# Layer boundary of a two-layer block: early splitting of the last down-projection weights, and a later residual store and sum of squares

A Trainium2 kernel in Tile, reviewed for correctness before it was run.

## The reference

~~~python
import jax, jax.numpy as jnp
from jax import lax
import numpy as np
D_MODEL = 1024
BATCH = 1
SEQ = 512
DEPTH = 2
HEAD_DIM = 64
FOX_HEADS = 8
NSA_HEADS = 8
NSA_KV_HEADS = 2
NSA_GROUP = NSA_HEADS // NSA_KV_HEADS
CMP_BLOCK = 32
CMP_STRIDE = 16
CMP_HIDDEN = 4 * HEAD_DIM
SEL_BLOCK = 64
SEL_TOPK = 16
WINDOW = 512
Q_BLOCK = 128
ROPE_THETA = 500000.0
ROPE_DIM = HEAD_DIM // 4
D_FF = 4 * D_MODEL
RMS_EPS = 1e-6
FORGET_BIAS_INIT = 3.0
FORCE_SCORE = 1e6
NEG_BIG = -1e30
FOX_W = FOX_HEADS * HEAD_DIM
NSA_W = NSA_HEADS * HEAD_DIM
KV_W = NSA_KV_HEADS * HEAD_DIM
SPLITS = (FOX_W, FOX_W, FOX_W, FOX_HEADS, NSA_W, 6 * KV_W, 3 * NSA_HEADS, D_MODEL, D_MODEL)
D_IN = sum(SPLITS)
kernel_name = 'hybrid_fox_nsa_block'
def rmsnorm(x, g):
    xf = x.astype(jnp.float32)
    y = xf * lax.rsqrt(jnp.mean(xf * xf, axis=-1, keepdims=True) + RMS_EPS)
    return (y * g.astype(jnp.float32)).astype(x.dtype)
def partial_rope(t, pos):
    half = ROPE_DIM // 2
    inv = ROPE_THETA ** (-jnp.arange(half, dtype=jnp.float32) / half)
    ang = pos.astype(jnp.float32)[:, None] * inv[None, :]
    cos, sin = jnp.cos(ang), jnp.sin(ang)
    x1 = t[..., :half].astype(jnp.float32)
    x2 = t[..., half:ROPE_DIM].astype(jnp.float32)
    rot = jnp.concatenate([x1 * cos - x2 * sin, x2 * cos + x1 * sin], axis=-1)
    return jnp.concatenate([rot.astype(t.dtype), t[..., ROPE_DIM:]], axis=-1)
def to_heads(t, n):
    B, T, _ = t.shape
    return t.reshape(B, T, n, HEAD_DIM).transpose(0, 2, 1, 3)
def from_heads(o):
    B, H, T, dh = o.shape
    return o.transpose(0, 2, 1, 3).reshape(B, T, H * dh)
def n_cmp_blocks(T):
    return (T - CMP_BLOCK) // CMP_STRIDE + 1
def cmp_end_positions(T):
    return jnp.arange(n_cmp_blocks(T)) * CMP_STRIDE + CMP_BLOCK - 1
def cmp_to_sel_matrix(T):
    nc, n_sel = n_cmp_blocks(T), T // SEL_BLOCK
    cs = np.arange(nc) * CMP_STRIDE
    ce = cs + CMP_BLOCK
    ss = np.arange(n_sel) * SEL_BLOCK
    se = ss + SEL_BLOCK
    ov = np.clip(np.minimum(ce[:, None], se[None, :]) - np.maximum(cs[:, None], ss[None, :]), 0, None)
    return (ov / CMP_BLOCK).astype(np.float32)
def fox_attention(q, k, v, log_f):
    B, H, T, dh = q.shape
    c = jnp.cumsum(log_f, axis=-1)
    nb = T // Q_BLOCK
    qb = q.reshape(B, H, nb, Q_BLOCK, dh).transpose(2, 0, 1, 3, 4)
    cb = c.reshape(B, H, nb, Q_BLOCK).transpose(2, 0, 1, 3)
    kpos = jnp.arange(T)
    scale = HEAD_DIM ** -0.5
    def block(args):
        i, qi, ci = args
        qpos = i * Q_BLOCK + jnp.arange(Q_BLOCK)
        s = jnp.einsum('bhqd,bhkd->bhqk', qi, k, preferred_element_type=jnp.float32) * scale
        s = s + ci[..., :, None] - c[..., None, :]
        s = jnp.where(kpos[None, :] <= qpos[:, None], s, -jnp.inf)
        p = jax.nn.softmax(s, axis=-1)
        return jnp.einsum('bhqk,bhkd->bhqd', p.astype(v.dtype), v)
    out = lax.map(block, (jnp.arange(nb), qb, cb))
    return out.transpose(1, 2, 0, 3, 4).reshape(B, H, T, dh)
def compress_blocks(t, pos_emb, w1, b1, w2, b2):
    B, G, T, dh = t.shape
    nc = n_cmp_blocks(T)
    idx = np.arange(nc)[:, None] * CMP_STRIDE + np.arange(CMP_BLOCK)[None, :]
    blocks = t[:, :, idx, :] + pos_emb
    flat = blocks.reshape(B, G, nc, CMP_BLOCK * dh)
    return jax.nn.gelu(flat @ w1 + b1) @ w2 + b2
def nsa_attention(q, kc, vc, ks, vs, kw, vw):
    B, G, R, T, dh = q.shape
    n_sel = T // SEL_BLOCK
    top = min(SEL_TOPK, n_sel)
    nb = T // Q_BLOCK
    scale = HEAD_DIM ** -0.5
    cmp_end = cmp_end_positions(T)
    sel_map = jnp.asarray(cmp_to_sel_matrix(T))
    ks_blocks = ks.reshape(B, G, n_sel, SEL_BLOCK, dh)
    vs_blocks = vs.reshape(B, G, n_sel, SEL_BLOCK, dh)
    pad = ((0, 0), (0, 0), (WINDOW, 0), (0, 0))
    kw_pad = jnp.pad(kw, pad)
    vw_pad = jnp.pad(vw, pad)
    gather = jax.vmap(jax.vmap(lambda blocks, ix: blocks[ix]))
    qb = q.reshape(B, G, R, nb, Q_BLOCK, dh).transpose(3, 0, 1, 2, 4, 5)
    sel_ids = jnp.arange(n_sel)
    blk_start = sel_ids * SEL_BLOCK
    def block(args):
        i, qi = args
        q0 = i * Q_BLOCK
        qpos = q0 + jnp.arange(Q_BLOCK)
        s = jnp.einsum('bgrqd,bgnd->bgrqn', qi, kc, preferred_element_type=jnp.float32) * scale
        valid_c = cmp_end[None, :] <= qpos[:, None]
        p_c = jax.nn.softmax(jnp.where(valid_c, s, NEG_BIG), axis=-1) * valid_c
        o_c = jnp.einsum('bgrqn,bgnd->bgrqd', p_c.astype(vc.dtype), vc)
        imp = jnp.einsum('bgrqn,ns->bgqs', p_c, sel_map)
        future = blk_start[None, :] > qpos[:, None]
        forced = (sel_ids[None, :] == (qpos // SEL_BLOCK)[:, None]) | (sel_ids[None, :] == 0)
        imp = jnp.where(future, -1.0, jnp.where(forced, FORCE_SCORE, imp))
        _, idx = lax.top_k(imp, top)
        kg = gather(ks_blocks, idx).reshape(B, G, Q_BLOCK, top * SEL_BLOCK, dh)
        vg = gather(vs_blocks, idx).reshape(B, G, Q_BLOCK, top * SEL_BLOCK, dh)
        kpos = (idx[..., None] * SEL_BLOCK + jnp.arange(SEL_BLOCK)).reshape(B, G, Q_BLOCK, top * SEL_BLOCK)
        valid_s = kpos <= qpos[None, None, :, None]
        s = jnp.einsum('bgrqd,bgqkd->bgrqk', qi, kg, preferred_element_type=jnp.float32) * scale
        p_s = jax.nn.softmax(jnp.where(valid_s[:, :, None], s, -jnp.inf), axis=-1)
        o_s = jnp.einsum('bgrqk,bgqkd->bgrqd', p_s.astype(vg.dtype), vg)
        kwin = lax.dynamic_slice_in_dim(kw_pad, q0, WINDOW + Q_BLOCK, axis=2)
        vwin = lax.dynamic_slice_in_dim(vw_pad, q0, WINDOW + Q_BLOCK, axis=2)
        kpos_w = q0 - WINDOW + jnp.arange(WINDOW + Q_BLOCK)
        diff = qpos[:, None] - kpos_w[None, :]
        valid_w = (kpos_w[None, :] >= 0) & (diff >= 0) & (diff < WINDOW)
        s = jnp.einsum('bgrqd,bgkd->bgrqk', qi, kwin, preferred_element_type=jnp.float32) * scale
        p_w = jax.nn.softmax(jnp.where(valid_w, s, -jnp.inf), axis=-1)
        o_w = jnp.einsum('bgrqk,bgkd->bgrqd', p_w.astype(vwin.dtype), vwin)
        return o_c, o_s, o_w
    o_c, o_s, o_w = lax.map(block, (jnp.arange(nb), qb))
    unblock = lambda o: o.transpose(1, 2, 3, 0, 4, 5).reshape(B, G, R, T, dh)
    return unblock(o_c), unblock(o_s), unblock(o_w)
def hybrid_layer(x, norm_mix, w_in, b_forget, cmp_pos, cmp_w1, cmp_b1, cmp_w2, cmp_b2,
                 w_o_fox, w_o_nsa, w_out, norm_mlp, w_up, w_down):
    B, T, _ = x.shape
    h = rmsnorm(x, norm_mix)
    proj = h @ w_in
    q_a, k_a, v_a, f_a, q_b, kv_b, g_b, gate_a, gate_b = jnp.split(
        proj, np.cumsum(SPLITS)[:-1].tolist(), axis=-1)
    log_f = jax.nn.log_sigmoid((f_a + b_forget).astype(jnp.float32)).transpose(0, 2, 1)
    o_a = fox_attention(to_heads(q_a, FOX_HEADS), to_heads(k_a, FOX_HEADS), to_heads(v_a, FOX_HEADS), log_f)
    y_a = from_heads(o_a) @ w_o_fox
    pos = jnp.arange(T)
    q_n = partial_rope(to_heads(q_b, NSA_HEADS), pos).reshape(B, NSA_KV_HEADS, NSA_GROUP, T, HEAD_DIM)
    kc, vc, ks, vs, kw, vw = [to_heads(t, NSA_KV_HEADS) for t in jnp.split(kv_b, 6, axis=-1)]
    kc = compress_blocks(kc, cmp_pos[0], cmp_w1[0], cmp_b1[0], cmp_w2[0], cmp_b2[0])
    kc = partial_rope(kc, cmp_end_positions(T))
    vc = compress_blocks(vc, cmp_pos[1], cmp_w1[1], cmp_b1[1], cmp_w2[1], cmp_b2[1])
    ks = partial_rope(ks, pos)
    kw = partial_rope(kw, pos)
    o_c, o_s, o_w = nsa_attention(q_n, kc, vc, ks, vs, kw, vw)
    g = jax.nn.sigmoid(g_b).reshape(B, T, NSA_HEADS, 3).transpose(0, 2, 1, 3)
    g = g.reshape(B, NSA_KV_HEADS, NSA_GROUP, T, 3)
    o_n = g[..., 0:1] * o_c + g[..., 1:2] * o_s + g[..., 2:3] * o_w
    y_b = from_heads(o_n.reshape(B, NSA_HEADS, T, HEAD_DIM)) @ w_o_nsa
    mixed = jax.nn.sigmoid(gate_a) * y_a + jax.nn.sigmoid(gate_b) * y_b
    x = x + mixed @ w_out
    h = rmsnorm(x, norm_mlp)
    return x + jnp.square(jax.nn.relu(h @ w_up)) @ w_down
def setup_inputs(seed: int = 0) -> dict:
    key = jax.random.key(seed)
    ks = jax.random.split(key, 17)
    f32 = jnp.float32
    nrm = lambda k, shape, fan_in: jax.random.normal(k, shape, f32) * fan_in ** -0.5
    return {
        'x': jax.random.normal(ks[0], (BATCH, SEQ, D_MODEL), f32),
        'norm_mix': 1.0 + 0.02 * jax.random.normal(ks[1], (DEPTH, D_MODEL), f32),
        'w_in': nrm(ks[2], (DEPTH, D_MODEL, D_IN), D_MODEL),
        'b_forget': FORGET_BIAS_INIT + 0.1 * jax.random.normal(ks[3], (DEPTH, FOX_HEADS), f32),
        'cmp_pos': 0.02 * jax.random.normal(ks[4], (DEPTH, 2, CMP_BLOCK, HEAD_DIM), f32),
        'cmp_w1': nrm(ks[5], (DEPTH, 2, CMP_BLOCK * HEAD_DIM, CMP_HIDDEN), CMP_BLOCK * HEAD_DIM),
        'cmp_b1': 0.02 * jax.random.normal(ks[6], (DEPTH, 2, CMP_HIDDEN), f32),
        'cmp_w2': nrm(ks[7], (DEPTH, 2, CMP_HIDDEN, HEAD_DIM), CMP_HIDDEN),
        'cmp_b2': 0.02 * jax.random.normal(ks[8], (DEPTH, 2, HEAD_DIM), f32),
        'w_o_fox': nrm(ks[9], (DEPTH, FOX_W, D_MODEL), FOX_W),
        'w_o_nsa': nrm(ks[10], (DEPTH, NSA_W, D_MODEL), NSA_W),
        'w_out': nrm(ks[11], (DEPTH, D_MODEL, D_MODEL), D_MODEL),
        'norm_mlp': 1.0 + 0.02 * jax.random.normal(ks[12], (DEPTH, D_MODEL), f32),
        'w_up': nrm(ks[13], (DEPTH, D_MODEL, D_FF), D_MODEL),
        'w_down': 0.5 * nrm(ks[14], (DEPTH, D_FF, D_MODEL), D_FF),
        'norm_final': 1.0 + 0.02 * jax.random.normal(ks[15], (D_MODEL,), f32),
    }
def reference(x, norm_mix, w_in, b_forget, cmp_pos, cmp_w1, cmp_b1, cmp_w2, cmp_b2,
              w_o_fox, w_o_nsa, w_out, norm_mlp, w_up, w_down, norm_final):
    for l in range(DEPTH):
        x = hybrid_layer(x, norm_mix[l], w_in[l], b_forget[l], cmp_pos[l], cmp_w1[l], cmp_b1[l],
                         cmp_w2[l], cmp_b2[l], w_o_fox[l], w_o_nsa[l], w_out[l],
                         norm_mlp[l], w_up[l], w_down[l])
    return rmsnorm(x, norm_final)
_drawn_inputs = setup_inputs
def setup_inputs(seed=0):
    import zlib
    import numpy as np
    out = dict(_drawn_inputs(seed))
    spreads = {}
    factors = {'norm_mix': 6.233,
     'b_forget': 3.511,
     'cmp_pos': 8.0,
     'cmp_b1': 8.0,
     'cmp_b2': 7.141,
     'norm_mlp': 3.565,
     'norm_final': 2.855}
    for name, (base, spread) in spreads.items():
        noise = np.random.default_rng([zlib.crc32(name.encode()), seed]).standard_normal(out[name].shape)
        drawn = base * np.exp(spread * noise) if base else spread * noise
        out[name] = __import__('jax').numpy.asarray(drawn.astype(out[name].dtype))
    for name, factor in factors.items():
        out[name] = (out[name] * factor).astype(out[name].dtype)
    return out
~~~

## The kernel before

This version passed the check below.

Parts that the change does not touch are left out, as marked.

~~~python
from collections import deque
from contextlib import ExitStack
import numpy as np
import concourse.bacc as bacc
import concourse.bass as bass
import concourse.tile as tile
from concourse import mybir
from concourse.bass_utils import run_bass_kernel_spmd
F32 = mybir.dt.float32
F32R = mybir.dt.float32r
AF = mybir.ActivationFunctionType
OP = mybir.AluOpType
AX = mybir.AxisListType
L = 2
D = 1024
T = 512
KT = D // 128
NB = T // 128
HD = 64
NEG = -1e30
BIG = 3.0e38
SWAP = [8, 9, 10, 11, 12, 13, 14, 15, 0, 1, 2, 3, 4, 5, 6, 7] + list(range(16, 32))
C_QA, C_KA, C_VA, C_F, C_QB = 0, 512, 1024, 1536, 1544
C_KC, C_VC, C_KS, C_VS, C_KW, C_VW = (2056 + 128 * i for i in range(6))
C_G, C_GA, C_GB = 2824, 2848, 3872
COLS = dict(b1=4, b2k=1, pos_k=16, pos_v=16, w2k=256, w2v=128, bf=8, b2v=64)
OFF, N_SMALL = {}, 0
# ... lines 28 to 30 left out
CONST = dict(ident=128, tri=128, mask=512, cmask=128, rowv=4, ccmp=64, scmp=64)
COFF, N_CONST = {}, 0
# ... lines 33 to 66 left out
def layout(a):
    d = {}
    d["xT"] = np.ascontiguousarray(a["x"].reshape(T, D).T.reshape(KT, 128, T))
    wb, wva, wg2, wo, wout, wup, wdn, wds, w1, small = ([] for _ in range(10))
    for l in range(L):
        w = a["w_in"][l]
# ... lines 73 to 78 left out
        wb.append(col_blocks(w[:, cols]))
        wva.append(row_chunks(w[:, C_VA:C_VA + 512]))
        g2 = np.concatenate([w[:, C_VS:C_VS + 128], w[:, C_VW:C_VW + 128],
                             w[:, C_F:C_F + 8], w[:, C_G:C_G + 24]], axis=1)
# ... lines 83 to 95 left out
        if l + 1 < L:
            wd3 = kp(3072, 3)
            wdt = (wd[3840:].reshape(2, 128, 2, 4, 128).transpose(2, 1, 3, 0, 4).reshape(2, 128, 1024))
        else:
            wde = col_blocks(wd[3072:])
        w1.append(a["cmp_w1"][l].reshape(2, 8, 2, 128, 256).transpose(0, 1, 3, 2, 4))
        s = {}
        s["b1"] = a["cmp_b1"][l].reshape(2, 2, 128).transpose(2, 1, 0).reshape(128, 4)
        s["b2k"] = np.tile(a["cmp_b2"][l, 0], 2)[:, None]
# ... lines 105 to 112 left out
    st = lambda v: np.ascontiguousarray(np.stack(v), dtype=np.float32)
    d["wb"], d["wva"], d["wg2"], d["wo"] = st(wb), st(wva), st(wg2), st(wo)
    d["wout"], d["wup"], d["wdn"], d["wds"], d["w1"], d["small"] = (
        st(v) for v in (wout, wup, wdn, wds, w1, small))
# ... lines 117 to 128 left out
class Body:
    def __init__(self, ctx, tc, nc, a):
        self.tc, self.nc, self.a = tc, nc, a
        P = lambda name, bufs, **kw: ctx.enter_context(tc.tile_pool(name=name, bufs=bufs, **kw))
# ... lines 133 to 136 left out
    BUFS = dict(raw=2, wh=2, wl=2, uh=8, ul=8, oh=8, ol=8, va=4, kd=2, q2=3, vn=1, e=2, t2=12, tmp=3,
                hl=1, r=1, crs=2, sx=3, small=1, cc=1, s4=6, big=1, kcz=1, g4=2)
    def t(self, tag, shape, dt=F32, name=None):
        return self.sb.tile(shape, dt, name=name or tag, tag=tag, bufs=self.BUFS[tag])
    def p(self, tag):
        return self.ps.tile([128, 512], F32, name="ps_" + tag, tag=tag, bufs=2)
    def fetch(self):
        if self.plan and self.plan[0] is not None:
            src, n, *tag = self.plan.popleft()
            tag = tag[0] if tag else self.raws.popleft() if self.raws else "raw"
            raw = self.t(tag, [128, 1024], name="raw")
            self.nc.sync.dma_start(raw[:, :n], src)
            self.loaded.append((raw, src, n))
    def convert(self):
        nc = self.nc
        if not self.loaded:
# ... lines 153 to 155 left out
        raw, src, n = self.loaded.popleft()
        if self.spots:
            h, lo = self.spots.popleft()
        else:
            h = self.t("wh", [128, 1024], F32R)
            lo = self.t("wl", [128, 1024], F32R)
# ... lines 162 to 165 left out
    def weights(self, src, n=1024):
        if not self.split:
            self.convert()
        h, lo, s, m = self.split.popleft()
        assert str(s) == str(src) and m == n, (s, src, n)
        return h, lo
    def ahead(self):
        if not self.split:
            self.convert()
    spots = ()
    raws = deque()
    def gemm(self, ps, w, k0, xs, ks=8, start=True, stop=True):
        h, lo = w
        mm = self.nc.tensor.matmul
        for i in range(ks):
            xh, xl = xs[i]
            c = slice((k0 + i) * 128, (k0 + i + 1) * 128)
            mm(ps, h[:, c], xh, start=start and i == 0, stop=False)
            mm(ps, h[:, c], xl, start=False, stop=False)
            mm(ps, lo[:, c], xh, start=False, stop=stop and i == ks - 1)
            if i == self.LEAD:
                self.ahead()
            if i % 2 == 1:
                yield
    LEAD = 1
    def block(self, src, xs, done, tag="mm"):
        w = self.weights(src)
        ps = self.p(tag)
        yield from self.gemm(ps, w, 0, xs)
        done(ps)
    def make_u(self, x, g, k):
# ... lines 197 to 201 left out
        return h, lo
    def sumsq(self, x, acc, last=False):
        nc = self.nc
        n = x.shape[-1]
        s = self.t("tmp", [128, T], name="sq")[:, :n]
        nc.scalar.activation(s, x, AF.Square)
        if not acc:
            self.sums = 0
            return [s]
        if last == "apart":
            return acc + [s]
        self.sums += 1
        if self.sums == 6:
            self.table(AF.Sqrt, s)
        o = acc[0]
        nc.vector.tensor_tensor(o, o, s, op=OP.add)
        return [o]
    def table(self, f, after):
        self.nc.scalar.activation(self.t("s4", [128, 1], name="warm"), after[:, :1], f)
    def rstd(self, acc, tags=("O", "O"), wait=iter(()), exp=True, copy=True):
        nc = self.nc
        n = acc[0].shape[-1] // 128
        ps = self.p(tags[0])
        for b in range(n):
            for i, t in enumerate(acc):
                nc.tensor.matmul(ps[:, 2 * b:2 * b + 2], t[:, b * 128:(b + 1) * 128],
                                 self.ones2, start=i == 0, stop=i == len(acc) - 1)
        v, s, y, z = (self.t("s4", [128, NB], name=k)[:, :n] for k in "vsyz")
        nc.vector.tensor_scalar(v, ps[:, 0:2 * n:2], 1.0 / D, 1e-6, op0=OP.mult, op1=OP.add)
# ... lines 231 to 246 left out
        R = self.t("r", [128, T], name="R")[:, :128 * n]
        nc.scalar.copy(R, ps)
        return R, rc
    def token_proj(self, srcs, n, banks, u):
        mm = self.nc.tensor.matmul
        for c in range(4):
# ... lines 253 to 260 left out
            if not first:
                h, lo = self.weights(srcs[c][0], 2 * n)
                if len(srcs[0]) == 2 and c == 1:
                    self.setup()
                parts = [(h[:, j * n:(j + 1) * n], lo[:, j * n:(j + 1) * n]) for j in range(2)]
            for j in range(2):
                uh, ul = u[2 * c + j]
                h, lo = parts[j]
                first, last = c == 0 and j == 0, c == 3 and j == 1
                for b in range(NB):
                    s = slice(b * 128, (b + 1) * 128)
# ... lines 272 to 296 left out
    def k_pair(self, x, fox=None):
        hl = self.hilo(x, 1.0)
        kd = self.t("kd", [128, 2, 2, T], F32R)
        for e in range(2):
            for f in range(2):
                self.nc.sync.dma_start(kd[f * 64:(f + 1) * 64, e].bitcast(F32),
                                         hl[e * 64:(e + 1) * 64].bitcast(F32))
            if fox is not None:
                h = 2 * fox + e
                self.nc.sync.dma_start(kd[64:66, e, 1].bitcast(F32), self.CC[h:h + 33:32].bitcast(F32))
        return kd
    def q_pair(self, x, fox=False):
        hl = self.hilo(x, 0.125)
        q2 = self.t("q2", [128, 2, T], F32R)
        for e in range(2):
            for f in range(2):
                self.nc.sync.dma_start(q2[f * 64:(f + 1) * 64, e].bitcast(F32),
                                         hl[e * 64:(e + 1) * 64, f].bitcast(F32))
        if not fox:
            return q2
        qx = []
        for e in range(2):
            t = self.t(("oh", "ol")[e], [128, T], F32R, name="qx")
            self.nc.gpsimd.memset(t[64:128].bitcast(F32), 0.0)
            self.nc.gpsimd.memset(t[64:66].bitcast(F32), 1.0)
            self.nc.sync.dma_start(t[:64].bitcast(F32), hl[e * 64:(e + 1) * 64, 0].bitcast(F32))
            qx.append(t)
        return q2, qx
    def scores(self, u):
        nc = self.nc
        q, k = u["q"](), u["k"]()
        E = self.t("e", [128, 1280], name="E")
# ... lines 329 to 349 left out
        for i in range(NB):
            e = u["E"][i]
            if "gate" in u:
                nc.vector.tensor_scalar(e, e, r[:, i:i + 1], None, op0=OP.mult)
            else:
                nc.scalar.activation(e, e, AF.Copy, scale=r[:, i:i + 1])
    def transposes(self, u):
        nc = self.nc
        E = u["E"]
        u["pt"] = []
        for g in range(3):
            ps = self.p("PT")
            if g < 2:
                todo = [(i, g) for i in range(g, NB)]
            else:
                todo = [(3, 3), (2, 2), (3, 2)]
            for j, (i, b) in enumerate(todo):
                nc.tensor.transpose(ps[:, j * 128:(j + 1) * 128], E[i][:, b * 128:(b + 1) * 128], self.ident)
            n = 128 * len(todo)
            h = self.t("t2", [128, T], F32R, name="pth")
            lo = self.t("t2", [128, T], F32R, name="ptl")
# ... lines 371 to 374 left out
    def values(self, u):
# ... lines 376 to 378 left out
        O = u["O"][0]
        first = u.get("first", True)
        pt = u["pt"]
        last = u.get("last", True)
        todo = [(0, 0, 0, 512), (1, 1, 0, 384), (2, 2, 128, 256), (3, 2, 0, 128)]
        for b, g, o, n in todo:
            v = u["v"](b)
            for f in range(2):
                nc.tensor.matmul(O[:, T - n:], v, pt[g][f][:, o:o + n],
                                 start=first and b == 0 and f == 0, stop=last and b == 3 and f == 1)
            yield
        if "after" in u:
# ... lines 391 to 428 left out
    def compress(self, kc, vc, small, l):
        nc, a = self.nc, self.a
        A = []
        for x, pos in ((kc, "pos_k"), (vc, "pos_v")):
            t = [self.t("t2", [128, 8, 2, 32], name="ca") for _ in range(2)]
            v = x.rearrange("p (n j r) -> p r j n", j=8, r=2)
            for half in range(2):
# ... lines 436 to 438 left out
                for h in range(2):
                    for r in range(2):
                        copy = nc.scalar.copy if half else nc.vector.tensor_copy
                        copy(t[half][r * 64:(r + 1) * 64, :, h, :31], v[h * 64:(h + 1) * 64, r, :, half:half + 31])
                yield
            A.append(t)
        hp = self.p("O")
        loaded = deque()
        def load(c):
            for i in range(2 if c < 8 else 0):
                raw = self.t(("oh", "ol")[i], [128, T], name="w1")
                nc.sync.dma_start(raw, a["w1"][l, i, c].rearrange("p j m -> p (j m)"))
                loaded.append(raw)
        load(0)
# ... lines 453 to 482 left out
        G = self.t("tmp", [128, 4, 64], name="G")
        nc.vector.scalar_tensor_tensor(G, x3, 1.0, g, op0=OP.add, op1=OP.mult)
        G = G.rearrange("p (c i) n -> p c i n", c=2)
# ... lines 486 to 519 left out
    def cmp_probs(self, hk, q2):
        nc = self.nc
        sc = self.p("S")
        for r in range(4):
            q = q2[2 * hk + r // 2][:, r % 2]
            for f in range(2):
                nc.tensor.matmul(sc, self.kcz[:, hk, f, 96 - 32 * r:224 - 32 * r], q,
                                 start=r == 0 and f == 0, stop=r == 3 and f == 1)
        s = self.t("tmp", [128, T])
        nc.scalar.copy(s, sc)
# ... lines 530 to 568 left out
    def setup(self):
        nc, a = self.nc, self.a
        self.ct = self.cp.tile([128, N_CONST], F32, name="ct")
        nc.sync.dma_start(self.ct, a["const"])
        self.load_small(0)
        self.ident = self.const("ident")
        self.mask = self.const("mask")
        self.CC = self.cp.tile([40, T], F32R, name="CC")
        nc.vector.memset(self.CC.bitcast(F32), 0.0)
        self.kcz = self.cp.tile([128, 2, 2, 224], F32R, name="kcz")
        nc.gpsimd.memset(self.kcz.bitcast(F32), 0.0)
        self.vz = self.cp.tile([128, 2, 2, 128], F32R, name="vz")
# ... lines 581 to 596 left out
        nc.vector.scalar_tensor_tensor(p, p, 2.0, m, op0=OP.mult, op1=OP.subtract)
        ps = self.p("S")
        for b in range(NB):
            lg = p[:, b * 8:(b + 1) * 8]
            s = slice(b * 128, (b + 1) * 128)
            for k in range(b):
                nc.tensor.matmul(ps[:8, s], p[:, k * 8:(k + 1) * 8], self.ones2[:, :1].to_broadcast([128, 128]), start=k == 0, stop=False)
            nc.tensor.matmul(ps[:8, s], lg, self.const("tri"), start=b == 0, stop=True)
        nc.scalar.copy(self.CC[0:8], ps[:8])
        nc.vector.tensor_sub(self.CC[32:40], ps[:8], self.CC[0:8].bitcast(F32))
    BUFS.update(th=1, s32=5, gates=1, z=1)
    def bank(self):
        return self.p(self.turn_tag())
    def turn_tag(self):
        self.turn += 1
        return ("mm", "S", "PT", "O")[self.turn % 4]
    turn = -1
    def order(self, l):
        a = self.a
        flat = lambda ap: ap.rearrange("p k c -> p (k c)")
        wb = [flat(a["wb"][l, i]) for i in range(32)]
        for c in range(4):
            s = a["wva"][l, c]
            if l == 0 and c == 0:
                yield from ((s[:, j], 512) for j in range(2))
            else:
                yield flat(s), 1024
        yield from ((flat(a["wg2"][l, c]), 576) for c in range(4))
        for i in (0, 1, 2, 3, 8, 9, 4, 5, 6, 7, 10, 12, 13, 11):
            yield wb[i], 1024
        wo = [[flat(a["wo"][l, f, m]) for m in range(4)] for f in range(2)]
        for m in range(8):
            yield wb[16 + m], 1024
            if m % 2 == 1:
                yield wo[0][m // 2], 1024
            if m in (1, 3):
                yield wb[14 + m // 2], 1024
        yield from ((wb[24 + m], 1024) for m in range(8))
        yield from ((wo[1][m], 1024) for m in range(4))
        yield from ((flat(a["wout"][l, m]), 1024) for m in range(8))
        yield from ((flat(a["wup"][l, j]), 1024) for j in range(self.PLAIN))
        yield from ((flat(a["wdn"][l, m]), 1024) for m in range(8))
        yield None
        if l + 1 < L:
            yield from ((a["wdt"][m], 1024, "e") for m in range(2))
        else:
            yield from ((flat(a["wde"][m]), 1024, *(("e",) if m < 2 else ())) for m in range(8))
    def layer(self, l, u):
        nc, a = self.nc, self.a
        wb = a["wb"][l].rearrange("m p k c -> m p (k c)")
        va = [self.p(t) for t in ("S", "S", "PT", "PT")]
        src = [[a["wva"][l, c].rearrange("p j m -> p (j m)")] for c in range(4)]
        if l == 0:
            src[0] = [a["wva"][l, 0][:, j] for j in range(2)]
        g = self.token_proj(src, 512, va, u)
        for _ in range(6 if l else 8):
            next(g)
        self.R, self.rc = R, rc = self.rstd(self.acc, ("O", "O"), wait=g)
        if l:
            self.pinned()
        run(g)
        small = self.small
        g2 = [self.p(t) for t in ("mm", "mm", "O", "O")]
        g = self.token_proj([[a["wg2"][l, c].rearrange("p j m -> p (j m)")] for c in range(4)], 288, g2, u)
        VF = []
        for b in range(NB):
            v = self.t("va", [128, 8, 128], F32R, name="vf")
            pv = va[b].rearrange("p (h d) -> p h d", h=8)
            nc.scalar.activation(v[:, :, :64], pv, AF.Copy, scale=rc[:, b:b + 1])
            nc.vector.scalar_tensor_tensor(v[:, :, 64:], pv, rc[:, b:b + 1], v[:, :, :64].bitcast(F32),
                                           op0=OP.mult, op1=OP.subtract)
            VF.append(v)
        run(g)
        VN = self.t("vn", [128, NB, 4, 128], F32R)
        z = self.t("z", [128, NB, 8])
        th = self.t("th", [128, NB, 24])
        rch = self.t("s4", [128, NB], name="rch")
        nc.vector.tensor_scalar(rch, rc, 0.5, None, op0=OP.mult)
        for b in range(NB):
            pv = g2[b][:, :256].rearrange("p (h d) -> p h d", h=4)
            r = rc[:, b:b + 1]
            nc.vector.scalar_tensor_tensor(z[:, b], g2[b][:, 256:264], r, small[:, OFF["bf"]:OFF["bf"] + 8],
                                           op0=OP.mult, op1=OP.add)
            nc.scalar.activation(th[:, b], g2[b][:, 264:288], AF.Tanh, scale=rch[:, b:b + 1])
            nc.scalar.activation(VN[:, b, :, :64], pv, AF.Copy, scale=r)
            nc.vector.scalar_tensor_tensor(VN[:, b, :, 64:], pv, r, VN[:, b, :, :64].bitcast(F32),
                                           op0=OP.mult, op1=OP.subtract)
        self.gates = gt = self.t("gates", [128, NB, 3, 8])
        nc.vector.tensor_scalar(gt, th.rearrange("p b (h c) -> p b c h", c=3), 0.5, 0.5, op0=OP.mult, op1=OP.add)
        for b in range(NB):
            nc.vector.tensor_scalar(gt[:, b, 0], gt[:, b, 0], self.const("rowv")[:, b:b + 1], None, op0=OP.mult)
        self.CRS = self.t("crs", [128, 2, T])
        nc.sync.dma_start(self.CRS, a["rope"])
        for i in range(2):
            nc.vector.tensor_tensor(self.CRS[:, i], self.CRS[:, i], R, op=OP.mult)
        self.forget(z.rearrange("p b h -> p (b h)"))
        st = {}
        def proj(i, key, fn, tag="mm"):
            def done(ps):
                st[key] = fn(ps)
            return self.block(wb[i], u, done, tag)
        def fox_unit(h):
            p, e = divmod(h, 2)
            un = dict(q=lambda: st["qa", p][0][:, e], qx=lambda: st["qa", p][1][e], k=lambda: st["ka", p][:, e], O=[None],
                      ready=lambda: ("qa", p) in st and ("ka", p) in st,
                      v=lambda b: VF[b][:, h])
            def after():
                if e == 0:
                    st["oa", p] = self.t("tmp2", [128, T], name="o")
                self.out_half(un["O"][0], st["oa", p], e)
                if e == 1:
                    st["oa", p] = self.out_pair(st["oa", p])
            un["after"] = after
# ... lines 710 to 729 left out
        MA = [self.t("va", [128, 2, T], name="ma") for _ in range(4)]
        ya = [st["oa", p] for p in range(4)]
        def nsa_units(h):
            p, e = divmod(h, 2)
            hk, r = divmod(h, 4)
            O = [None]
# ... lines 736 to 742 left out
            q = lambda: st["qb", p][:, e]
            ready = lambda: ("qb", p) in st and "ks" in st
            a_ = dict(ready=ready, q=q, k=lambda: st["ks"][:, hk], O=O, v=lambda b: VN[:, b, hk], last=False,
                      gate=lambda: gt[:, :, 1, h])
            b_ = dict(ready=lambda: hk in self.pc and "kw" in st, q=q, k=lambda: st["kw"][:, hk], O=O, v=lambda b: VN[:, b, 2 + hk], first=False, last=False,
                      gate=lambda: gt[:, :, 2, h], after=after)
            return [a_, b_]
        def half(kind, m, w):
            xs = ya if kind == 0 else yb
            ps = self.p("mm")
            yield from self.gemm(ps, w, 4 * (m % 2), xs, ks=4)
            st["y"] = ps
        def gate_tanh(ps, tag="tmp"):
# ... lines 756 to 802 left out
        for k in range(KT):
            nc.scalar.dma_start(x[k], self.x_src[k])
        acc = []
        gm = self.gain[:, 16 * l + 8:16 * l + 16]
        u = []
        for m in range(8):
            ps = self.bank()
            w = self.weights(a["wout"][l, m].rearrange("p k c -> p (k c)"))
            run(self.gemm(ps, w, 0, mixed))
            nc.vector.tensor_add(x[m], x[m], ps)
            u.append(self.make_u(x[m], gm, m))
            acc = self.sumsq(x[m], acc, m == 7)
        return self.mlp(l, x, u, acc, gm)
    PLAIN = 8
    def mlp(self, l, x, u, acc, gm):
        nc, a = self.nc, self.a
        S = Pairs(self, l, x, gm)
        c4 = lambda: self.t("crs", [128, 2, T], name="c")
        def plain(c, out):
            hl = [(self.t("oh", [128, T], F32R), self.t("ol", [128, T], F32R)) for _ in range(2)]
            out += hl
            for _ in range(4):
                yield
            for i in range(2):
                h, lo = hl[i]
                nc.scalar.copy(h, c[:, i])
                yield
                nc.vector.tensor_tensor(lo, c[:, i], h.bitcast(F32), op=OP.subtract)
        R = None
        pend = []
        acts = []
        def act(ps, half):
            c = half[0][:, half[1]]
            nc.vector.scalar_tensor_tensor(c, ps, 0.0, R, op0=OP.max, op1=OP.mult)
            nc.scalar.activation(c, c, AF.Square)
            if half[1]:
                run(plain(half[0], acts))
        halves = []
        S.load(0)
        for j in range(self.PLAIN):
            ps = self.bank()
            w = self.weights(a["wup"][l, j].rearrange("p k c -> p (k c)"))
            run(self.gemm(ps, w, 0, u))
            if j % 2 == 0:
                c = c4()
            pend.append((ps, (c, j % 2)))
            if j == 0:
                continue
            if R is None:
                R, _ = self.rstd(acc, (self.turn_tag(), self.turn_tag()))
                prep = S.prepare(R)
            for p in pend:
                act(*p)
            pend = []
            next(prep, None)
            next(prep, None)
        def downs():
            for m in range(8):
                ps = self.bank()
                w = self.weights(a["wdn"][l, m].rearrange("p k c -> p (k c)"))
                yield from self.gemm(ps, w, 0, acts)
                nc.vector.tensor_add(x[m], x[m], ps)
                yield
        D = downs()
        chunks = [S.chunk(c, 4) for c in (1, 2)]
        if l + 1 < L:
            chunks.append(S.chunk(3, 3))
        conv = S.convert(0)
        for i in range(40):
            next(D)
            if i % 5 in (0, 4):
                for _ in range(4):
                    next(prep, None)
            if i == 32:
                S.load(1)
            if i % 5 == 2 and i > 10:
                next(conv, None)
                if i > 20:
                    next(conv, None)
        run(prep)
        run(conv)
        todo = S.todo
        up = lambda g: S.up(g, c4)
        last = []
        mark = len(nc.cur_bb.bb.instructions)
        c = up(4)
        todo.append(S.combos(c, chunks[0], 0))
        for p, g in enumerate((5, 6, 7)):
            c = up(g)
            todo.append(S.combos(c, chunks[0], p + 1))
        c = up(8)
        S.down(chunks[0])
        todo.append(S.combos(c, chunks[1], 0))
        for p, g in enumerate((9, 10, 11)):
            c = up(g)
            todo.append(S.combos(c, chunks[1], p + 1))
        c = up(12)
        S.down(chunks[1])
        if l + 1 < L:
            todo.append(S.combos(c, chunks[2], 0))
            for p, g in enumerate((13, 14)):
                c = up(g)
                todo.append(S.combos(c, chunks[2], p + 1))
            c = up(15)
            todo.append(plain(c, last))
            S.down(chunks[2])
        else:
            todo.append(plain(c, last))
            for g in (13, 14, 15):
                c = up(g)
                todo.append(plain(c, last))
        S.flush()
        self.pinned = lambda: S.pin(mark)
        u_next = []
        if l + 1 < L:
            acc = []
            self.load_small(l + 1)
            for m in range(8):
                ps = self.bank()
                if m % 4 == 0:
                    w = self.weights(a["wdt"][m // 4])
                run(self.gemm(ps, w, 2 * (m % 4), last, ks=2))
                nc.vector.tensor_add(x[m], x[m], ps)
                nc.scalar.dma_start(self.xs[m], x[m])
                for k in range(max(m - 1, 0), m) if m < 7 else (6, 7):
                    u_next.append(self.make_u(x[k], self.gain[:, 16 * l + 16:16 * l + 24], k))
            for m in range(8):
                acc = self.sumsq(x[m], acc, m == 7)
        else:
            self.pinned()
            self.last(x, last, a["wde"])
        self.acc = acc
        return u_next
    def last(self, x, acts, wdn):
        nc, a = self.nc, self.a
        n = T // 2
        spots = []
        for _ in range(2):
            t = self.t("kd", [128, 2, 1024], F32R, name="wkd")
            spots.append((t[:, 0], t[:, 1]))
        for tag in ("va", "va", "q2"):
            spots.append(tuple(self.t(tag, [128, 1024], F32R, name="w" + tag) for _ in range(2)))
        t = self.t("vn", [128, 2, 1024], F32R, name="wvn")
        spots.append((t[:, 0], t[:, 1]))
        spots = deque(spots)
        self.spots = spots
        ws = []
        xs = [[(h[:, s], lo[:, s]) for h, lo in acts] for s in (slice(0, n), slice(n, T))]
        def weigh():
            ws.append(self.weights(wdn[len(ws)].rearrange("p k c -> p (k c)")))
        def products(f, m):
            if f == 0 and m:
                weigh()
            ps = self.bank()[:, :n]
            if f == 0 and m == 0:
                weigh()
                yield from self.gemm(ps, ws[0], 0, xs[f][:7], ks=7, stop=False)
                p1 = self.bank()[:, :n]
                weigh()
                yield from self.gemm(p1, ws[1], 0, xs[f][:7], ks=7, stop=False)
                yield from self.gemm(ps, ws[0], 7, xs[f][7:], ks=1, start=False)
                add(f, 0, ps)
                yield from self.gemm(p1, ws[1], 7, xs[f][7:], ks=1, start=False)
                add(f, 1, p1)
            else:
                yield from self.gemm(ps, ws[m], 0, xs[f])
                add(f, m, ps)
        def add(f, m, ps):
            xm = x[m][:, f * n:(f + 1) * n]
            nc.vector.tensor_add(xm, xm, ps)
            acc[f] = self.sumsq(xm, acc[f], m == 7 and ("sum", "apart")[f])
            nc.scalar.activation(xm, xm, AF.Copy, scale=self.gain[:, 32 + m:33 + m])
        def out(f, wait):
            R, _ = self.rstd(acc[f], (self.turn_tag(), self.turn_tag()), wait=wait, exp=False, copy=f == 0)
            for k, w in ((0, 1), (1, 1), (2, 2), (4, 2), (6, 2)):
                y = self.t("t2", [128, 2, n], name="y")[:, :w]
                for j in range(w):
                    eng = nc.gpsimd if f == 0 and k + j in (0, 3, 5, 7) else nc.vector
                    eng.tensor_tensor(y[:, j], x[k + j][:, f * n:(f + 1) * n], R, op=OP.mult)
                nc.sync.dma_start(a["yT"][f, :, k:k + w], y)
        acc = [[], []]
        run(chain(*[products(0, m) for m in (0, 2, 3, 4, 5, 6, 7)]))
        rest = chain(*[products(1, m) for m in range(8)])
        for _ in range(6):
            next(rest)
        out(0, rest)
        run(rest)
        out(1, iter(()))
    FOX_FILL = 1.8
    NSA_FILL = 0.95
    BUFS.update(tmp2=1)
    WARM = 10
    def load_small(self, l):
        if l < L:
            self.small = self.t("small", [128, N_SMALL])
            self.nc.sync.dma_start(self.small, self.a["small"][l])
    def first_u(self, u, k):
        x = self.t("t2", [128, T], name="x")
        self.nc.sync.dma_start(x, self.a["xT"][k])
        u.append(self.make_u(x, self.gain[:, :8], k))
        self.acc = self.sumsq(x, self.acc, k == KT - 1)
    def go(self):
        nc, a = self.nc, self.a
        self.gain = self.cp.tile([128, 40], F32, name="gain")
        nc.sync.dma_start(self.gain, a["gain"])
        self.ones2 = self.cp.tile([128, 2], F32, name="ones")
        nc.vector.memset(self.ones2, 1.0)
# ... lines 1010 to 1016 left out
        self.xs = [self.dp.tile([128, T], F32, name=f"xs{k}") for k in range(KT)]
        self.x_src = [a["xT"][k] for k in range(KT)]
        self.acc, u = [], []
        self.plan = deque(x for l in range(L) for x in self.order(l))
        self.loaded, self.split = deque(), deque()
        self.raws = deque(("e", "e"))
        for l in range(L):
            u = self.layer(l, u)
            self.x_src = self.xs
class Pairs:
    def __init__(self, body, l, x, gm):
# ... lines 1028 to 1030 left out
        self.sums, self.rested = {}, set()
        self.todo = deque()
        wup, wds = body.a["wup"][l], body.a["wds"][l]
        flat = lambda m: wup[m].rearrange("p k c -> p (k c)")
# ... lines 1035 to 1046 left out
    def prepare(self, R):
# ... lines 1048 to 1050 left out
        one = lambda tag: b.t(tag, [128, 4, 256], F32R, name="b_" + tag)
        t3l, t4l, h11, l11 = (one("va") for _ in range(4))
        h21, l21, h22 = (one("q2") for _ in range(3))
        l22 = one("hl")
        xs = [(h11, l11), (t12h[:, 0], t12l[:, 0]), (t12h[:, 1], t12l[:, 1]), (t34h[:, 1], t4l),
              (t34h[:, 0], t3l), (h21, l21), (h22, l22)]
        self.xs = [[(h[:, p], lo[:, p]) for p in range(4)] for h, lo in xs]
        V = nc.vector
        for p in range(4):
# ... lines 1060 to 1073 left out
            A = nc.scalar
# ... lines 1075 to 1090 left out
    def pin(self, first):
        b, last = self.b, {}
        for i in self.nc.cur_bb.bb.instructions[first:]:
            if i.engine in last:
                b.tc.add_manual_dep(i, last[i.engine].name, mybir.DependencyInfo(
# ... lines 1096 to 1099 left out
    def combos(self, c, xs, p):
        b, nc = self.b, self.nc
        V, A = nc.vector, nc.scalar
# ... lines 1103 to 1110 left out
        for i, hl in enumerate(((q[:, 0], q[:, 2]), (h13[:, 0], l13[:, 0]), (h24[:, 0], l24[:, 0]),
                                (h24[:, 1], l24[:, 1]), (h13[:, 1], l13[:, 1]), (q[:, 1], q[:, 3]),
                                (z[:, 0], z[:, 1]))):
            xs[i][p] = hl
        sub = lambda o, x, y: V.tensor_tensor(o, x, y, op=OP.subtract)
        yield
# ... lines 1117 to 1133 left out
    def flush(self):
        self.close()
        while self.todo:
            run(self.todo.popleft())
    def load(self, k):
        if k < len(self.src):
# ... lines 1140 to 1142 left out
            for r in rows:
                t = b.t(("e", "raw")[k % 2], [128, 1024], name="raw")[:, :256 * p]
                self.nc.sync.dma_start(t, r)
                self.raw[k].append(t)
    def blocks(self, k):
# ... lines 1148 to 1150 left out
    def sum(self, k, i):
        if k < len(self.src):
            a11, _, a21, a22 = self.blocks(k)
            s = self.sums.setdefault(k, {})
            o = s[i] = self.b.t("sx", [128, 512])[:, :128 * self.src[k][2]]
            x, y = (a21, a22) if i == 1 else (s[1], a11)
            self.nc.vector.tensor_tensor(o, x, y, op=OP.add)
    def source(self, k, i):
# ... lines 1159 to 1161 left out
    def cast(self, k, i):
        ops = self.ops.setdefault(k, {})
        if k < len(self.src) and i not in ops:
            b = self.b
            n = 128 * self.src[k][2]
# ... lines 1167 to 1170 left out
    def rest(self, k, i):
        if k < len(self.src) and (k, i) not in self.rested:
            self.rested.add((k, i))
            nc = self.nc
# ... lines 1175 to 1177 left out
            a11, a12, a21, _ = self.blocks(k)
            if i == 0 and self.src[k][2] < 4:
                nc.vector.tensor_tensor(a11, a11, a21, op=OP.add)
            elif i == 0:
                nc.gpsimd.dma_start(a11, a21, accum_op=OP.add)
            elif i == 2:
                nc.gpsimd.dma_start(src, a12, accum_op=OP.add)
    def convert(self, k):
        self.sum(k, 1)
        self.sum(k, 2)
        for i in (0, 1, 2, 5, 4, 3, 6):
# ... lines 1189 to 1191 left out
            yield
    def product(self, ps, k, i, xs, new):
        h, lo = self.ops[k][i]
        n = len(xs[i])
        def mm(w, x, **kw):
            self.nc.tensor.matmul(ps, w, x, skip_group_check=True, **kw)
        for p in range(n):
            c = slice(p * 128, (p + 1) * 128)
            xh, xl = xs[i][p]
            mm(h[:, c], xh, start=new and p == 0, stop=False)
            mm(h[:, c], xl, start=False, stop=False)
            mm(lo[:, c], xh, start=False, stop=p == n - 1)
    def unit(self, xs, out):
        b, nc = self.b, self.nc
        A = nc.scalar
# ... lines 1207 to 1211 left out
        def product(ps, i, new=False):
            self.product(ps, k, i, xs, new)
        def side():
            if self.todo and next(self.todo[0], StopIteration) is StopIteration:
                self.todo.popleft()
        yz = b.t("tmp2", [128, 2, 256], name="yz")
        y, z = yz[:, 0], yz[:, 1]
# ... lines 1219 to 1268 left out
    def up(self, g, c4):
        V, A = self.nc.vector, self.nc.scalar
        c = c4()
        def out(i, ps, s=None):
# ... lines 1273 to 1276 left out
            elif i == 2:
                V.tensor_tensor(c[:, 1, 256:], s, ps, op=OP.subtract)
            else:
                A.activation(c[:, 0, :256], ps, AF.Relu)
                A.activation(c[:, :, 256:], c[:, :, 256:], AF.Relu)
                A.activation(c, c, AF.Square)
        self.unit(self.xs, out)
        return c
    def down(self, xs):
        V = self.nc.vector
        for m in range(4):
            x2, x1 = self.x[2 * m], self.x[2 * m + 1]
            def out(i, ps, s=None, x1=x1, x2=x2):
                xa = (x1[:, :256], x2[:, 256:], x1[:, 256:], x2[:, :256])[i]
                if s is not None:
                    V.tensor_tensor(xa, xa, s, op=OP.add)
                V.tensor_tensor(xa, xa, ps, op=OP.subtract if i == 2 else OP.add)
            self.unit(xs, out)
def chain(*gens):
    for g in gens:
# ... lines 1297 to 1302 left out
def alternate(a, b):
    live = [a, b]
    while live:
        for g in list(live):
            try:
                next(g)
            except StopIteration:
                live.remove(g)
            else:
                yield
def build(arrays):
    nc = bacc.Bacc("TRN2", target_bir_lowering=False, num_devices=1, dynamic_dma_scratch_size=4096)
    a = {k: nc.dram_tensor(k, v.shape, mybir.dt.from_np(v.dtype), kind="ExternalInput").ap()
         for k, v in arrays.items()}
    a["yT"] = nc.dram_tensor("yT", (2, 128, KT, T // 2), F32, kind="ExternalOutput").ap()
# ... lines 1318 to 1327 left out
~~~

## The change

The change shortens the gap between the two layers. While the last Strassen-style down products run, the `soon()` side generator splits the two `wdt` weight blocks into high and low parts ahead of time, in `va` buffers that the up-projection no longer needs. The squares for the next norm and the store of the residual to DRAM move into `late()`. The next layer calls it after its first value-projection steps, so that TensorE can start on that layer without waiting for them.

~~~diff
--- before.py
+++ after.py
@@ -648,10 +648,12 @@
         src = [[a["wva"][l, c].rearrange("p j m -> p (j m)")] for c in range(4)]
         if l == 0:
             src[0] = [a["wva"][l, 0][:, j] for j in range(2)]
         g = self.token_proj(src, 512, va, u)
-        for _ in range(6 if l else 8):
+        for i in range(6 if l else 8):
             next(g)
+            if l and i == 1:
+                self.acc = self.late()
         self.R, self.rc = R, rc = self.rstd(self.acc, ("O", "O"), wait=g)
         if l:
             self.pinned()
         run(g)
@@ -862,8 +864,14 @@
                 w = self.weights(a["wdn"][l, m].rearrange("p k c -> p (k c)"))
                 yield from self.gemm(ps, w, 0, acts)
                 nc.vector.tensor_add(x[m], x[m], ps)
                 yield
+        def soon():
+            for i in range(7):
+                if i in (3, 5):
+                    self.spots = deque([[self.t("va", [128, 1024], F32R, name="wva") for _ in range(2)]])
+                    self.convert()
+                yield
         D = downs()
         chunks = [S.chunk(c, 4) for c in (1, 2)]
         if l + 1 < L:
             chunks.append(S.chunk(3, 3))
@@ -904,8 +912,10 @@
                 c = up(g)
                 todo.append(S.combos(c, chunks[2], p + 1))
             c = up(15)
             todo.append(plain(c, last))
+            todo.append(iter([None] * 8))
+            todo.append(soon())
             S.down(chunks[2])
         else:
             todo.append(plain(c, last))
             for g in (13, 14, 15):
@@ -914,25 +924,27 @@
         S.flush()
         self.pinned = lambda: S.pin(mark)
         u_next = []
         if l + 1 < L:
-            acc = []
             self.load_small(l + 1)
             for m in range(8):
                 ps = self.bank()
                 if m % 4 == 0:
                     w = self.weights(a["wdt"][m // 4])
                 run(self.gemm(ps, w, 2 * (m % 4), last, ks=2))
                 nc.vector.tensor_add(x[m], x[m], ps)
-                nc.scalar.dma_start(self.xs[m], x[m])
                 for k in range(max(m - 1, 0), m) if m < 7 else (6, 7):
                     u_next.append(self.make_u(x[k], self.gain[:, 16 * l + 16:16 * l + 24], k))
-            for m in range(8):
-                acc = self.sumsq(x[m], acc, m == 7)
+            def late():
+                acc = []
+                for m in range(8):
+                    acc = self.sumsq(x[m], acc, m == 7)
+                    nc.sync.dma_start(self.xs[m], x[m])
+                return acc
+            self.late = late
         else:
             self.pinned()
             self.last(x, last, a["wde"])
-        self.acc = acc
         return u_next
     def last(self, x, acts, wdn):
         nc, a = self.nc, self.a
         n = T // 2
~~~

## The check

The check is the build for the chip, then a run in the instruction-level simulator with its race detector on. The run must end, and the outputs must be finite and agree with the reference within bounds. The ways it can end:

A. it passes
B. a data race: two accesses to the same memory (SBUF, PSUM or DRAM) that nothing orders, a PSUM bank conflict among them
C. a semaphore race: a wait that different increments can meet, or an increment or clear that is not ordered with a wait and can change what the wait sees
D. deadlock or hang: instructions wait on each other for ever, whether the build finds the cycle, the simulator stops, or the run times out
E. NaN or inf turns up in an output or on the way
F. wrong values: finite, but they differ from the reference by more than the check allows
G. a read of memory that was never written or still holds another tile's data, or an access out of bounds
H. the build refuses the kernel: no space, an operand or instruction that the hardware rules do not allow, or a check of the builder such as low-precision accumulation
I. the chip stops the program with an error

## The review, before the run

**Split weights, `soon()`.** Both calls set `self.spots` to one pair and run `self.convert()`. That pops the pair, and the empty deque is falsy, so later conversions go back to `wh`/`wl`.
- The plan after `None` is `wdt[0]`, `wdt[1]`, then layer 1's `wva`, so the two conversions take the two `wdt` blocks.
- `self.weights(a["wdt"][m // 4])` finds them in `split` in that order, with n = 1024 on both sides, so the assertion holds.
- `ahead()` at m = 0 finds `wdt[1]` and does nothing. At m = 4 it converts `wva[1,0]`, as before.
- If the loader has not yet passed `None`, `convert()` must return quietly: the `ahead()` in the last `wdn` product already meets that state. The pair set at i = 5 then stays in `spots` for a later call, which is harmless.

**`va` slots.** There are 4 slots of 1024 floats.
- The old holders are `t3l, t4l, h11, l11`, last read by the products of `up(15)`. Those precede `S.down(chunks[2])` in the code.
- `soon()` writes exactly four tiles, after `plain` (7 steps) and eight idle steps.
- The next users are layer 1's `VF` tiles, written after the `wdt` products have read the split weights. Order follows the code, with no growth in SBUF.

**Raw slots and pinned order: the place that deserves the least trust.** `S.pin(mark)` fixes each engine to code order, so a slot that waits on later code could close a cycle.
- `wdt` loads into `e`. If layer 0 has 24 units (12 up, 12 down), unit 22's sources are in `e` and unit 23's in `raw`.
- `soon()` converts on its 4th and 6th steps, side calls 20 and 22 of the final down. With about seven side calls per unit (the count is not shown), that is late in unit 22 or in unit 23. Unit 22's casts should be done by then.
- The second conversion probably ends in a fetch of a `wva` block into `raw`. This may wait for unit 23's casts, but those need no later SP transfer: all Pairs loads should be issued by then.
- A cycle would need `soon()` to run before unit 23's load, or before unit 22's casts in ACT order. The eight idle steps appear to be there to prevent that.

**`late()`.** It reads `x[m]` by `Square` and by DMA.
- No code between the `wdt` loop and the call rewrites `x`. Before the call, layer 1 allocates only PSUM tiles and weight buffers, so extending the life of `x` blocks nobody.
- `tmp` has three slots: one holds the running sum and the others rotate.
- The `s4` order (warm, then v, s, y, z) is unchanged.
- `self.acc` is assigned at i = 1, before `rstd`, and the loop runs to 6. Layer 1's own `last` uses a local `acc`, so removing `self.acc = acc` loses nothing.

**DRAM.** `self.xs[m]` is a pool tile. Its write on the SP queue precedes, in code, the reload `nc.scalar.dma_start(x[k], self.x_src[k])`, so Tile orders them with a completion wait. Changing the queue does not weaken that. The Trainium skill's DMA page says a dependent transfer needs the completion semaphore whatever the queue, and Tile supplies it.

**PSUM.** No bank allocation moves. `bank()` turns, the value banks and the `O` pair for `rstd` are as before.

**Numerics.** The split, the products and the order of the sum of squares are the same operations on the same data. Only their time changes. `Square` followed by the `Sqrt` warm-up keeps its order on ScalarE.

**Uninitialised reads.** All 1024 columns of each spot are written, since n = 1024, and `gemm` reads columns 0 to 1023 over m = 0..3.

Chances: A 83%, B 2%, C 1%, D 7%, E 1%, F 2%, G 2%, H 2%, I 0%.

Forecast: A

## The result

The version passed the check.

## An earlier try

An earlier version of this change deadlocked:

~~~text
DeadlockException: Deadlock detected!
Tile qx_9033 (needed by I-9034, InstMemset from kernel.py::320) is waiting for a slot of tag 'oh' of pool 'sb' (bufs=8); all of that tag's slots are held by k_oh_7573, k_oh_7574, k_oh_7731, k_oh_7732, k_oh_7889, k_oh_7890, oh_8039, oh_8041.
Tile qx_9037 (needed by I-9038, InstMemset from kernel.py::320) is waiting for a slot of tag 'ol' of pool 'sb' (bufs=8); all of that tag's slots are held by k_ol_7575, k_ol_7576, k_ol_7733, k_ol_7734, k_ol_7891, k_ol_7892, ol_8040, ol_8042.
Tile raw_8392 (needed by I-8393, InstDMACopy from kernel.py::148) is waiting for a slot of tag 'raw' (without tag= or offset=, a tile's tag is its name) of pool 'sb' (bufs=2); all of that tag's slots are held by raw_8155, raw_8157.
Tile wh_8351 (needed by I-8353, InstTensorCopy from kernel.py::162) is waiting for a slot of tag 'wh' (without tag= or offset=, a tile's tag is its name) of pool 'sb' (bufs=2); all of that tag's slots are held by k_q_7571, k_q_7887.
If the tiles on a line above must be live at the same time, raise bufs= for their tag or give some of them another tag.
  line 1334, in kernel: nc = build(arrays)
[cut]
~~~

From that version to this one:

~~~diff
--- before.py
+++ after.py
@@ -862,18 +862,19 @@
             for m in range(8):
                 ps = self.bank()
                 w = self.weights(a["wdn"][l, m].rearrange("p k c -> p (k c)"))
                 yield from self.gemm(ps, w, 0, acts)
                 nc.vector.tensor_add(x[m], x[m], ps)
                 yield
         def soon():
             for i in range(7):
                 if i in (3, 5):
+                    self.spots = deque([[self.t("va", [128, 1024], F32R, name="wva") for _ in range(2)]])
                     self.convert()
                 yield
         D = downs()
         chunks = [S.chunk(c, 4) for c in (1, 2)]
         if l + 1 < L:
             chunks.append(S.chunk(3, 3))
         conv = S.convert(0)
         for i in range(40):
             next(D)
~~~

## Which parts matter

Each of these was run through the same check:

- the change without its part at lines 652 to 654 (from `for _ in range(6 if l else 8):`) of the kernel before: deadlocked ("DeadlockException: Deadlock detected! / Tile G_1523 (needed by I-1524, InstTensorScalarPtr from kernel.py::484) is waiting for a slot of tag 'tmp' of pool 'sb' (bufs=3); all of that tag's slots are held by g_1516, sq_103, x3_1518. / Tile ps_mm_1638 (needed by I-1639, InstMatmult from kernel.py::183) is waiting for a slot of tag 'mm' of pool 'ps' (bufs=2); all of that tag's slots are held by ps_mm_1413, ps_mm_1569.")

## Why

**Split buffers (`va`).** The earlier try settles this place. It differed by one line, the `self.spots = deque(...)` in `soon()`. Without that line `convert()` falls back to `h = self.t("wh", [128, 1024], F32R)`.

The deadlock report shows `wh_8351` waiting while both `wh` slots are held by `k_q_7571` and `k_q_7887`. These look like the `q` tiles of `S.combos(c, chunks[2], p)`. That combination runs for three parts, and the report lists three groups of two `k_oh` and two `k_ol` tiles, to which `plain` adds two of each. The lines that allocate them are left out, so this is read from names and counts.

In code order the holders come first and the waiter second, but the holders' last reads come third. `S.down(chunks[2])` has four units that read those operands, and `soon()` runs as a side generator inside it. `S.pin` chains each engine to code order, so work behind the waiting copy cannot pass it. Most likely TensorE then cannot reach the reads that would free `wh`. The report is cut and does not print that chain. The `raw`, `oh` and `ol` waiters have higher numbers than their holders too; the `qx` tiles belong to the next layer's `q_pair` and look like consequences.

In the passing version the four `wva` tiles take the four `va` slots. Their previous holders are `t3l, t4l, h11, l11` from `prepare`, which `self.unit(self.xs, out)` reads for the last time in `up(15)`, before `S.down(chunks[2])`. The holders' last reads precede the waiter, so no cycle closes through these slots. The next `va` users are layer 1's `VF` tiles, written after the `wdt` products have read the split weights.

**`late()` and the accumulator.** The run without the call at `i == 1` deadlocked. `self.acc = acc` is gone from `mlp`, so without the call layer 1's `rstd(self.acc, ...)` reads the accumulator left by `first_u`. `sumsq` keeps its running sum in the first `sq` tile, here `sq_103`, which must then live through all of layer 0.

`tmp` has three slots. `nc.vector.scalar_tensor_tensor(G, x3, 1.0, g, ...)` needs `G`, `x3` and `g` together. The report shows `G_1523` waiting on `g_1516`, `sq_103` and `x3_1518`. The holder's last read is in layer 1, after the waiter. With the call, `sq_103` is last read by layer 0's own `rstd`, before `compress`. The new sum lives only from `late()` to layer 1's `rstd`.

**DRAM.** `late()` also holds the only store `nc.sync.dma_start(self.xs[m], x[m])`. The reload `nc.scalar.dma_start(x[k], self.x_src[k])` comes later in layer 1. Tile tracks the pool tile and orders the two, and the race detector raised nothing.

**Numerics.** The same products and the same order of squares run on the same data, only at other times.

**Not settled.** These were not run: `soon()` without the eight idle steps of `iter([None] * 8)`, the call at another `i`, and the store kept on the scalar queue. The number of side calls per unit lies in lines left out.

## On a chip

The store of `xs` and its reload go out on different queues; the Trainium skill's DMA page says that only the completion semaphore orders dependent transfers, so on a chip this rests on the wait that Tile generates. No timing was shown, so whether the earlier split and later squares shorten the layer boundary is open.

## The review in hindsight

The forecast was right. The deciding step was in the `va` paragraph: the old holders are "last read by the products of `up(15)`", ahead of `S.down(chunks[2])`. The earlier try shows that this choice of tag separates the pass from a deadlock.

The review checked how the spots are popped and in which order the blocks are converted. It never asked why `soon()` does not use the usual `wh`/`wl`, and so did not see that `wh` is still held while that down runs; the lines that allocate its holders are left out of the code as printed. It put its doubt on `raw`, which the earlier try's report does list among the waiters, and on the idle steps, and left that part with "should" and "appear to be". The earlier try already had the idle steps and still deadlocked on `wh`, so those steps alone did not prevent that cycle.

It checked that `self.acc` is assigned before `rstd` and counted three `tmp` slots. The run without the call shows that a missed assignment would have failed in `compress` for want of a `tmp` slot.

## What to carry to other kernels

When work is moved earlier into a stretch whose engines are pinned to code order, list the holders of every tag it allocates and find each holder's last read. If one needed to free a slot comes later in code than the new write, the build can deadlock, as the `wh` try did. When an assignment moves to a later call, also ask what the old value keeps alive: a stale accumulator in a three-slot tag was enough to block an expression that needs all three slots.
